# A change to a kernel

A Trainium2 kernel in Tile. Each change is traced through the code before it is run; then its result is given, and at the end why.

## The inputs

From the reference program:

~~~python
D_MODEL = 2048
BATCH = 1
SEQ = 256
DEPTH = 1
HEAD_DIM = 128
A_Q_HEADS = 8
A_KV_HEADS = 2
A_REP = A_Q_HEADS // A_KV_HEADS
WINDOW = 128
BLOCK = 128
B_HEADS = 4
D_FF = 5632
ROPE_THETA = 10000.0
EPS = 1e-6
NEG_INF = -1e30
A_Q = A_Q_HEADS * HEAD_DIM
A_KV = A_KV_HEADS * HEAD_DIM
A_WIDTH = A_Q
B_QK = B_HEADS * 2 * HEAD_DIM
B_V = B_HEADS * 2 * HEAD_DIM
B_WIDTH = B_V
GATE_W = 2 * D_MODEL
W_IN_COLS = A_Q + 2 * A_KV + 2 * B_QK + B_V + GATE_W
SPLITS = tuple(np.cumsum([A_Q, A_KV, A_KV, B_QK, B_QK, B_V, D_MODEL])[:].tolist())
kernel_name = "hybrid_gated_window_gqa_diff_attn_macaron"
_drawn_inputs = setup_inputs
def setup_inputs(seed: int = 0) -> dict:
    key = jax.random.key(seed)
    ks = jax.random.split(key, 24)
    L = DEPTH
    def nrm(k, shape, fan_in):
        return jax.random.normal(k, shape, jnp.float32) * (fan_in ** -0.5)
    def gain(k, dim):
        return 1.0 + 0.05 * jax.random.normal(k, (L, dim), jnp.float32)
    return {
        "x": jax.random.normal(ks[0], (BATCH, SEQ, D_MODEL), jnp.float32),
        "ffn1_pre_g": gain(ks[1], D_MODEL),
        "ffn1_w_gate": nrm(ks[2], (L, D_MODEL, D_FF), D_MODEL),
        "ffn1_w_up": nrm(ks[3], (L, D_MODEL, D_FF), D_MODEL),
        "ffn1_w_down": nrm(ks[4], (L, D_FF, D_MODEL), D_FF),
        "ffn1_post_g": gain(ks[5], D_MODEL),
        "mix_pre_g": gain(ks[6], D_MODEL),
        "w_in": nrm(ks[7], (L, D_MODEL, W_IN_COLS), D_MODEL),
        "gate_bias": 0.01 * jax.random.normal(ks[8], (L, GATE_W), jnp.float32),
        "sink_logit": 0.5 * jax.random.normal(ks[9], (L, A_Q_HEADS), jnp.float32),
        "lambda_q1": 0.1 * jax.random.normal(ks[10], (L, HEAD_DIM), jnp.float32),
        "lambda_k1": 0.1 * jax.random.normal(ks[11], (L, HEAD_DIM), jnp.float32),
        "lambda_q2": 0.1 * jax.random.normal(ks[12], (L, HEAD_DIM), jnp.float32),
        "lambda_k2": 0.1 * jax.random.normal(ks[13], (L, HEAD_DIM), jnp.float32),
        "subln_g": gain(ks[14], 2 * HEAD_DIM),
        "w_proj_a": nrm(ks[15], (L, A_WIDTH, D_MODEL), A_WIDTH),
        "w_proj_b": nrm(ks[16], (L, B_WIDTH, D_MODEL), B_WIDTH),
        "w_out": nrm(ks[17], (L, D_MODEL, D_MODEL), D_MODEL),
        "mix_post_g": gain(ks[18], D_MODEL),
        "ffn2_pre_g": gain(ks[19], D_MODEL),
        "ffn2_w_gate": nrm(ks[20], (L, D_MODEL, D_FF), D_MODEL),
        "ffn2_w_up": nrm(ks[21], (L, D_MODEL, D_FF), D_MODEL),
        "ffn2_w_down": nrm(ks[22], (L, D_FF, D_MODEL), D_FF),
        "ffn2_post_g": gain(ks[23], D_MODEL),
    }
def setup_inputs(seed=0):
    import zlib
    import numpy as np
    out = dict(_drawn_inputs(seed))
    spreads = {}
    factors = {'gate_bias': 8.0, 'sink_logit': 8.0, 'ffn2_post_g': 3.646}
    for name, (base, spread) in spreads.items():
        noise = np.random.default_rng([zlib.crc32(name.encode()), seed]).standard_normal(out[name].shape)
        drawn = base * np.exp(spread * noise) if base else spread * noise
        out[name] = __import__('jax').numpy.asarray(drawn.astype(out[name].dtype))
    for name, factor in factors.items():
        out[name] = (out[name] * factor).astype(out[name].dtype)
    return out
~~~

## The kernel

This version passes the check below. Parts that the changes do not touch are left out, as marked.

~~~python
import math
from contextlib import ExitStack, nullcontext
import numpy as np
import concourse.bass as bass
import concourse.tile as tile
from concourse import mybir
from concourse.masks import make_identity
from concourse._compat import with_exitstack
F32 = mybir.dt.float32
F32R = mybir.dt.float32r
AF = mybir.ActivationFunctionType
ALU = mybir.AluOpType
AX = mybir.AxisListType
P = 128
D = 2048
SEQ = 256
# ... lines 17 to 21 left out
NC = 512
EPS = 1e-6
SCALE = HD ** -0.5
LAM_INIT = 0.8 - 0.6 * math.exp(-0.3 * 0)
NEG = -1e30
OFF_QA, OFF_KV, OFF_QB, OFF_KB, OFF_VB, OFF_GA, OFF_GB = 0, 1024, 1536, 2560, 3584, 4608, 6656
KU = D // (2 * P)
# ... lines 29 to 37 stand in the diff
    ctx: ExitStack,
    tc: tile.TileContext,
    x, ffn1_pre_g, ffn1_w_gate, ffn1_w_up, ffn1_w_down, ffn1_post_g,
    mix_pre_g, w_in, gate_bias, sink_logit, lambda_q1, lambda_k1, lambda_q2,
    lambda_k2, subln_g, w_proj_a, w_proj_b, w_out, mix_post_g,
    ffn2_pre_g, ffn2_w_gate, ffn2_w_up, ffn2_w_down, ffn2_post_g,
    c_rope, c_mask,
    out,
# ... lines 46 to 76 stand in the diff
        return ap.bitcast(F32)
# ... lines 78 to 84 stand in the diff
    ident_r = const.tile([P, P], F32R, name="ident_r")
    sink = const.tile([P, NQ], F32, name="sink")
# ... lines 87 to 89 left out
    gains = t2()[0:16, 0:P]
    nc.scalar.dma_start(gains, ffn1_pre_g[0].rearrange("(k p) -> k p", p=P))
    make_identity(nc, ident)
    warm = t2p.tile([P, NC], mybir.dt.bfloat16, tag="t2", name=nm("warm"))
    nc.vector.memset(warm, 0.0)
    wacc = acc_tile()
    for _ in range(WARM):
# ... lines 97 to 134 stand in the diff
    def mm3(o, lhi, llo, rhi, rlo, first, last):
        nc.tensor.matmul(o, lhi, rhi, start=first, stop=False)
        nc.tensor.matmul(o, llo, rhi, start=False, stop=False)
        nc.tensor.matmul(o, lhi, rlo, start=False, stop=last)
    deferred = []
    ticker = [None]
    def later(fn, n=1):
        deferred.append([n, fn])
    def pump():
        for d in list(deferred):
            d[0] -= 1
            if d[0] <= 0:
                deferred.remove(d)
                d[1]()
        if ticker[0] is not None:
            try:
                next(ticker[0])
            except StopIteration:
                ticker[0] = None
    def drain():
        while deferred or ticker[0] is not None:
            pump()
    def run_block(start, nu, lhs, after, lag=0, pre=None, tail=None):
        acc = [acc_tile(), acc_tile()]
        for i in range(nu + lag):
            if pre is not None:
                if i == 0:
                    pre(0, 0)
                    if not lag:
                        pre(0, 1)
                if i + 1 < nu:
                    pre(i + 1, 0)
                k = i - lag if lag else i + 1
                if 0 <= k < nu:
                    pre(k, 1)
            if tail is not None and i == nu + lag - 1:
                tail(0, 0)
# ... lines 172 to 187 stand in the diff
        nc.vector.tensor_scalar(v, ss, mul, add, ALU.mult, ALU.add)
        r = small(w, tag + "r")
        nc.gpsimd.tensor_tensor(r, v, mhalf.to_broadcast([P, w]) if w > 1 else mhalf, ALU.pow)
        return r
    xT = {}
    upd = {}
    r_pre = [None, None]
    pre_ss = [None, None]
    def make_xT(gi):
        done = set()
        def pre(u, h):
# ... lines 199 to 201 left out
                lo_of.clear()
            done.add((u, h))
# ... lines 204 to 210 stand in the diff
            if h == 0:
                xT[u] = xTp.tile([P, 2, 2, SEQ], F32R, tag="xT", name=nm("xT"))
            t = xT[u][:, :, :, h * P:(h + 1) * P]
            gs = [gT[:, 16 * gi + 2 * u + j:16 * gi + 2 * u + j + 1] for j in range(2)]
            for j in range(2):
                hi_of[h] = nc.scalar.activation(t[:, 0, j, :], tp[:, j, :], AF.Copy, scale=gs[j])
# ... lines 217 to 222 left out
            if u % 2:
                n = u // 2
                def sq():
                    with queued(hi_of[h]):
                        nc.scalar.activation(t2(), x_sb[h][:, n * NC:(n + 1) * NC], AF.Square,
                                             accum_out=pre_ss[h][:, n:n + 1])
# ... lines 229 to 235 stand in the diff
                r_pre[h] = rsqrt_of(s1, 1.0 / D, EPS, "pn")
# ... lines 237 to 267 stand in the diff
        else:
            src = acc
        if n < 3:
            nc.scalar.activation(t2(), src, AF.Square, accum_out=ss[:, n:n + 1])
            nc.vector.tensor_tensor(fv, src, gb, ALU.mult)
            if n == 2:
                nc.vector.reduce_sum(ss[:, 3:4], ss[:, 0:3], axis=AX.X)
                nc.vector.tensor_scalar(ss[:, 3:4], ss[:, 3:4], mul, add, ALU.mult, ALU.add)
        else:
            s1, v = small(1, "q1"), small(1, "qv")
            if add_prev:
                nc.vector.scalar_tensor_tensor(t2(), src, 1.0, src, ALU.mult, ALU.mult, accum_out=s1)
            else:
                nc.scalar.activation(t2(), src, AF.Square, accum_out=s1)
            nc.vector.scalar_tensor_tensor(v, s1, mul, ss[:, 3:4], ALU.mult, ALU.add)
            pw = small(1, "qr")
            pi = nc.gpsimd.tensor_tensor(pw, v, mhalf, ALU.pow)
            if add_prev:
                with queued(pi):
                    nc.gpsimd.tensor_tensor(fv, src, gb, ALU.mult)
# ... lines 288 to 366 stand in the diff
    def constants():
        gains2 = t2()[0:34, 0:P]
# ... lines 369 to 372 left out
        mask_f = t2()[:, 0:256].rearrange("p (a b) -> p a b", b=P)
# ... lines 374 to 389 left out
        def gains_T():
            gtp = tp_tile()
# ... lines 392 to 402 stand in the diff
        nc.vector.tensor_scalar_mul(t, t, r_pre[h])
        roper[h] = t
    def rope_apply(acc, h, nh):
        w = nh * HD
        a, b = t2(), t2()
        av = acc[:, 0:w].rearrange("p (n d) -> p n d", d=HD)
        bv = b[:, 0:w].rearrange("p (n d) -> p n d", d=HD)
        tb = roper[h]
        nc.vector.tensor_tensor(a[:, 0:w].rearrange("p (n d) -> p n d", d=HD), av,
                                tb[:, 0:HD].unsqueeze(1).to_broadcast([P, nh, HD]), ALU.mult)
        for q in range(2):
            o = slice(q * 64, q * 64 + 64)
            i = slice(64 - q * 64, 128 - q * 64)
            nc.vector.tensor_tensor(bv[:, :, o], av[:, :, i],
                                    tb[:, HD + q * 64:HD + q * 64 + 64].unsqueeze(1).to_broadcast([P, nh, 64]), ALU.mult)
        nc.vector.tensor_tensor(a[:, 0:w], a[:, 0:w], b[:, 0:w], ALU.add)
        return a
    def split_v(acc, t, h):
        nc.scalar.activation(t[0], acc, AF.Copy, scale=r_pre[h])
# ... lines 422 to 470 stand in the diff
            self.s, self.h, self.hh = s, h, hh
# ... lines 472 to 481 stand in the diff
            e = t2()
            for c in range(2):
                nc.scalar.activation(e[:, c * 256:c * 256 + 256], sc[:, c, :], AF.Exp, bias=nm_[:, c:c + 1],
                                     scale=SCALE, accum_out=rs[:, c:c + 1])
            nc.vector.reciprocal(rc, rs)
            nc.vector.tensor_mul(rc[:, 1:2], rc[:, 1:2], nlam)
            nc.vector.tensor_scalar_mul(e[:, 256:512], e[:, 256:512], rc[:, 1:2])
# ... lines 489 to 500 stand in the diff
            ss = small(1, "bss")
            nc.scalar.activation(o[:, 256:512], pv, AF.Square, accum_out=ss)
            r = rsqrt_of(ss, 1.0 / 256, EPS, "b")
            nc.vector.tensor_scalar_mul(o[:, 0:256], pv, r)
# ... lines 505 to 514 stand in the diff
                g = gT[:, 48 + j:49 + j]
                nc.scalar.activation(t[:, 0, 2 * hh + j, :], tp[:, j, :], AF.Copy, scale=g)
                nc.vector.scalar_tensor_tensor(t[:, 1, 2 * hh + j, :], tp[:, j, :], g, f32(t[:, 0, 2 * hh + j, :]),
                                               ALU.mult, ALU.subtract)
    class ItemA:
        def __init__(self, h, p):
            self.h, self.p = h, p
        def s0(self):
# ... lines 523 to 529 stand in the diff
                mm3(sc[:, i, :], q[:, 0, qi, :], q[:, 1, qi, :], kva["k"][:, 0, g, :], kva["k"][:, 1, g, :], True, False)
                nc.tensor.matmul(sc[:, i, mb * P:(mb + 1) * P], ident_r, mask_r[:, h, :], start=False, stop=True)
            mx, nm_, rs, rc, d = (small(2, t) for t in ("mx", "nm", "rs", "rc", "d"))
            hs = slice(2 * p, 2 * p + 2)
            nc.vector.reduce_max(mx, sc, axis=AX.X)
            nc.vector.scalar_tensor_tensor(nm_, mx, -SCALE, nsink[:, hs], ALU.mult, ALU.min)
            nc.vector.tensor_tensor(d, nm_, sink[:, hs], ALU.add)
            e = t2()
            for i in range(2):
                nc.scalar.activation(e[:, i * 256:i * 256 + 256], sc[:, i, :], AF.Exp, bias=nm_[:, i:i + 1],
                                     scale=SCALE, accum_out=rs[:, i:i + 1])
            es = small(2, "es")
            nc.scalar.activation(es, d, AF.Exp)
            nc.vector.tensor_tensor(rs, rs, es, ALU.add)
            nc.vector.reciprocal(rc, rs)
            for i in range(2):
# ... lines 546 to 559 stand in the diff
            pv = at_tile()[:, 0, :]
# ... lines 561 to 571 stand in the diff
        def s3(self):
            pass
    def pipeline(items, offs):
        n = len(items)
        for t in range(n + offs[-1]):
            for st, o in enumerate(offs):
# ... lines 578 to 630 stand in the diff
def _constants():
    inv = np.float32(10000.0) ** (-np.arange(0, HD, 2, dtype=np.float32) / np.float32(HD))
    ang = np.arange(SEQ, dtype=np.float32)[:, None] * inv[None, :].astype(np.float32)
# ... lines 634 to 639 left out
def kernel(**inputs):
# ... lines 641 to 646 left out
    for name, a in named:
        a = np.ascontiguousarray(a)
        arrays[f"in_{name}"] = a
        args.append(nc.dram_tensor(f"in_{name}", a.shape, mybir.dt.from_np(a.dtype), kind="ExternalInput").ap())
    args.append(nc.dram_tensor("out_0", (1, SEQ, D), F32, kind="ExternalOutput").ap())
# ... lines 652 to 655 left out
~~~

## The check

Each version is built for the chip and then run in the instruction-level simulator with its race detector on. The run must end, and the outputs must be finite and agree with the reference within bounds. A version can fail by a data race, a semaphore race, a deadlock, NaN or inf, wrong values, a read of memory that it has not written, or a refusal by the build. The simulator fills memory that was never written with NaN and refuses most reads of bytes that still belong to an earlier tile. Tile gives a tile its slot at its first write; tiles of one tag take their slots in the order in which the code first writes them, while other ready work may be reordered; a deadlock over slots is found when the kernel is built.

## Change 1, to the kernel above

~~~diff
--- before.py
+++ after.py
@@ -29,9 +29,9 @@
 LAG = 2
 LAG_END = 3
 LA = 2
-SP0, SP1 = 3, 3
-PACE0 = 5
+NS = 2
 AHEAD = 2
+PARTS = ((0, 3), (3, 7), (7, 11))
 WARM = 7
 @with_exitstack
 def encoder_layer(
@@ -46,31 +46,33 @@
 ):
     nc = tc.nc
     const = ctx.enter_context(tc.tile_pool(name="const", bufs=1))
-    xpool = ctx.enter_context(tc.tile_pool(name="xpool", bufs=1))
-    rawp = ctx.enter_context(tc.tile_pool(name="rawp", bufs=4))
-    wp = ctx.enter_context(tc.tile_pool(name="wp", bufs=10))
-    g4p = ctx.enter_context(tc.tile_pool(name="g4p", bufs=20))
+    rawp = ctx.enter_context(tc.tile_pool(name="rawp", bufs=3))
+    wp = ctx.enter_context(tc.tile_pool(name="wp", bufs=6))
+    bigp = ctx.enter_context(tc.tile_pool(name="bigp", bufs=10))
     xTp = ctx.enter_context(tc.tile_pool(name="xTp", bufs=KU))
-    t2p = ctx.enter_context(tc.tile_pool(name="t2p", bufs=6))
-    bcp = ctx.enter_context(tc.tile_pool(name="bcp", bufs=2))
+    t2p = ctx.enter_context(tc.tile_pool(name="t2p", bufs=8))
     sm = ctx.enter_context(tc.tile_pool(name="sm", bufs=4))
-    accp = ctx.enter_context(tc.tile_pool(name="accp", bufs=4, space=bass.MemoryType.PSUM))
-    tpp = ctx.enter_context(tc.tile_pool(name="tpp", bufs=2, space=bass.MemoryType.PSUM))
-    atp = ctx.enter_context(tc.tile_pool(name="atp", bufs=2, space=bass.MemoryType.PSUM))
+    accp = ctx.enter_context(tc.tile_pool(name="accp", bufs=7, space=bass.MemoryType.PSUM))
+    tpp = ctx.enter_context(tc.tile_pool(name="tpp", bufs=1, space=bass.MemoryType.PSUM))
+    drp = ctx.enter_context(tc.tile_pool(name="drp", bufs=1, space=bass.MemoryType.DRAM))
     uid = [0]
     def nm(s):
         uid[0] += 1
         return f"{s}_{uid[0]}"
     def acc_tile():
         return accp.tile([P, NC], F32, tag="acc", name=nm("acc"))
-    def tp_tile():
+    flip = [0]
+    def tp_tile(alt=False):
+        flip[0] ^= 1
+        if alt and flip[0]:
+            return accp.tile([P, 4, P], F32, tag="acc", name=nm("tpa"))
         return tpp.tile([P, 4, P], F32, tag="tp", name=nm("tp"))
     def at_tile():
-        return atp.tile([P, 2, 256], F32, tag="at", name=nm("at"))
-    def t2():
-        return t2p.tile([P, NC], F32, tag="t2", name=nm("t2"))
-    def g4(shape, dt=F32R):
-        return g4p.tile([P] + shape, dt, tag="g4", name=nm("g4"))
+        return accp.tile([P, 2, 256], F32, tag="acc", name=nm("at"))
+    def t2(dt=F32):
+        return t2p.tile([P, NC], dt, tag="t2", name=nm("t2"))
+    def big(shape, dt=F32R):
+        return bigp.tile([P] + shape, dt, tag="big", name=nm("big"))
     def small(w, tag):
         return sm.tile([P, w], F32, tag=tag, name=nm(tag))
     def f32(ap):
@@ -78,7 +80,8 @@
     x_in = x[0]
     out_v = out[0]
     ident = const.tile([P, P], F32, name="ident")
-    x_sb = [xpool.tile([P, D], F32, name=f"x_sb{h}") for h in range(2)]
+    x_sb = [None, None]
+    x_dram = [drp.tile([P, D], F32, name=f"x_dram{h}") for h in range(2)]
     gT = const.tile([P, 50], F32, name="gT")
     rope = const.tile([P, 2, 256], F32, name="rope")
     mask_r = const.tile([P, 2, P], F32R, name="mask_r")
@@ -97,38 +100,68 @@
         nc.tensor.matmul(wacc, warm[:, 0:P], warm, start=True, stop=True)
     nc.gpsimd.memset(mhalf, -0.5)
     units = []
-    def add_block(w, r0, nu, c0):
+    def add_units(w, r0, rows, c0, kinds):
         start = len(units)
-        for u in range(nu):
-            units.append(w[r0 + 256 * u:r0 + 256 * u + 256, c0:c0 + NC])
+        r = r0
+        for k in kinds:
+            n, c = (512, NC) if k == "T" else (256, 2 * NC)
+            units.append((k, w[r:r + n, c0:c0 + c]))
+            r += n
+        assert r == r0 + rows
         return start
+    def add_tall(w, r0, rows, c0):
+        return add_units(w, r0, rows, c0, "T" * (rows // 512))
+    def add_wide(w, r0, rows, c0, ns=0):
+        return add_units(w, r0, rows, c0, "S" * ns + "N" * (rows // 256 - ns)), "S" * ns + "N" * (rows // 256 - ns)
     loaded, emitted = {}, {}
     spill, paced = set(), set()
     lo_of, hi_of = {}, {}
     def queued(ins):
         return nullcontext() if ins is None else tc.issue_after(ins.ins)
+    def load_unit(k, js=None):
+        kind, src = units[k]
+        if k not in loaded:
+            loaded[k] = rawp.tile([P, 4, NC], F32, tag="raw", name=nm("raw"))
+        raw = loaded[k]
+        if kind == "T":
+            src = src.rearrange("(j p) c -> p j c", p=P)
+            for j in js if js is not None else (slice(0, 4),):
+                nc.sync.dma_start(raw[:, j, :], src[:, j, :])
+        elif kind == "N":
+            nc.sync.dma_start(raw.rearrange("p (j c) w -> p j (c w)", c=2),
+                              src.rearrange("(j p) c -> p j c", p=P))
+        else:
+            v = raw.rearrange("p (c j) w -> p j c w", j=2)
+            for j in range(2):
+                nc.sync.dma_start(v[:, 1 - j], src[j * P:(j + 1) * P, :].rearrange("p (c w) -> p c w", c=2))
     def load_upto(i):
         for k in range(len(loaded), min(i + 1, len(units))):
-            loaded[k] = rawp.tile([P, 2, NC], F32, tag="raw", name=nm("raw"))
-            c = units[k].shape[1]
-            dst = loaded[k].rearrange("p a b -> p (a b)").rearrange("p (j c) -> p j c", c=c)
-            src = units[k].rearrange("(j p) c -> p j c", p=P)
-            for j in range(2) if k == 0 else (slice(None),):
-                nc.sync.dma_start(dst[:, j], src[:, j])
+            load_unit(k)
     def emit_upto(i):
         for k in range(len(emitted), min(i + 1, len(units))):
             load_upto(k)
-            raw = loaded[k]
-            if k in spill:
-                hi, lo = g4([2, NC]), g4([2, NC])
-            else:
-                hi = wp.tile([P, 2, NC], F32R, tag="w", name=nm("whi"))
-                lo = wp.tile([P, 2, NC], F32R, tag="w", name=nm("wlo"))
-            for j in range(2) if k == 0 else (slice(0, 2),):
-                nc.scalar.copy(hi[:, j], raw[:, j])
+            raw, kind = loaded[k], units[k][0]
+            def pair(pool=None):
+                if pool is None:
+                    return [wp.tile([P, 4, NC], F32R, tag="w", name=nm("w")) for _ in range(2)]
+                return [big([4, NC]), big([4, NC])]
+            def split(hi, lo, sl):
+                nc.scalar.copy(hi[:, sl], raw[:, sl])
                 with queued(lo_of.get(0) if k in paced else None):
-                    nc.vector.tensor_tensor(lo[:, j], raw[:, j], f32(hi[:, j]), ALU.subtract)
-            emitted[k] = (hi, lo)
+                    nc.vector.tensor_tensor(lo[:, sl], raw[:, sl], f32(hi[:, sl]), ALU.subtract)
+            hi, lo = pair("big" if k in spill else None)
+            if kind != "S":
+                for j in [slice(i, i + 1) for i in range(4)] if k == 0 else [slice(0, 4)]:
+                    split(hi, lo, j)
+                emitted[k] = (hi, lo)
+                continue
+            split(hi, lo, slice(0, 3))
+            nc.vector.tensor_tensor(raw[:, 1::2], raw[:, 1:3], raw[:, 3:4].to_broadcast([P, 2, NC]), ALU.add)
+            nc.vector.tensor_tensor(raw[:, 2], raw[:, 2], raw[:, 1], ALU.add)
+            nc.vector.tensor_tensor(raw[:, 0], raw[:, 0], raw[:, 2], ALU.add)
+            thi, tlo = pair("big")
+            split(thi, tlo, slice(0, 4))
+            emitted[k] = (hi, lo, thi, tlo)
     def weights(k):
         emit_upto(k + LA)
         return emitted[k]
@@ -172,16 +205,64 @@
             for h, u in ((0, i), (1, i - lag)):
                 if not 0 <= u < nu:
                     continue
-                whi, wlo = weights(start + u)
+                whi, wlo = weights(start + u // 2)
                 t = lhs(u, h)
                 for j in range(2):
-                    mm3(acc[h], t[:, 0, j, :], t[:, 1, j, :], whi[:, j, :], wlo[:, j, :],
+                    q = 2 * (u % 2) + j
+                    mm3(acc[h], t[:, 0, j, :], t[:, 1, j, :], whi[:, q, :], wlo[:, q, :],
                         u == 0 and j == 0, u == nu - 1 and j == 1)
                 if u == nu - 1:
-                    after(h, acc[h])
+                    after(h, 0, acc[h])
+            if i % 2:
+                pump()
+    def mm3s(o, t, w, q, first, last, skip=False):
+        nc.tensor.matmul(o, t[0], w[0][:, q, :], start=first, stop=False, skip_group_check=skip)
+        nc.tensor.matmul(o, t[1], w[0][:, q, :], start=False, stop=False, skip_group_check=skip)
+        nc.tensor.matmul(o, t[0], w[1][:, q, :], start=False, stop=last, skip_group_check=skip)
+    def run_wide(block, lhs, forms, after):
+        start, kinds = block
+        ns = kinds.count("S")
+        bank = {}
+        for u, kind in enumerate(kinds):
+            w = weights(start + u)
+            if kind == "S":
+                t = lhs(u, 0), lhs(u, 1)
+                a11, a12, a22 = [(t[h][:, 0, j, :], t[h][:, 1, j, :]) for h, j in ((0, 0), (0, 1), (1, 1))]
+                fm = forms(u)
+                s1, s2, s3, s4 = [(fm[:, 0, i, :], fm[:, 1, i, :]) for i in range(4)]
+                ops = {"P1": (a11, w[0:2], 1), "P2": (a12, w[0:2], 0), "P3": (s4, w[0:2], 2),
+                       "Q5": (s1, w[2:4], 1), "P7": (s3, w[2:4], 3), "P6": (s2, w[2:4], 2), "Q4": (a22, w[2:4], 0)}
+                order = ("P1", "P2", "P6", "Q5", "P3", "P7", "Q4") if u == ns - 1 else \
+                    ("P1", "P2", "P3", "Q5", "P7", "P6", "Q4")
+                for o in order:
+                    if u == 0:
+                        bank[o] = acc_tile()
+                    mm3s(bank[o], *ops[o], u == 0, u == ns - 1)
+                if u == ns - 1:
+                    a, u2, v = t2(), t2(), t2()
+                    nc.scalar.copy(a, bank["P1"])
+                    nc.vector.tensor_tensor(bank["P2"], bank["P2"], a, ALU.add)
+                    nc.vector.tensor_tensor(u2, bank["P6"], a, ALU.add)
+                    nc.vector.tensor_tensor(v, bank["Q5"], u2, ALU.subtract)
+                    nc.vector.tensor_tensor(bank["P3"], bank["P3"], v, ALU.add)
+                    nc.vector.tensor_tensor(u2, bank["P7"], u2, ALU.add)
+                    nc.vector.tensor_tensor(bank["P1"], bank["Q5"], u2, ALU.subtract)
+                    nc.vector.tensor_tensor(bank["Q4"], bank["Q4"], u2, ALU.add)
+            else:
+                if u == 0:
+                    bank.update(zip(("P2", "P3", "P1", "Q4"), [acc_tile() for _ in range(4)]))
+                order = (("P2", 0, 0), ("P3", 0, 1), ("P1", 1, 1), ("Q4", 1, 0)) if ns else \
+                    (("P2", 0, 0), ("P3", 0, 1), ("Q4", 1, 0), ("P1", 1, 1))
+                for o, h, c in order:
+                    t = lhs(u, h)
+                    for j in range(2):
+                        mm3s(bank[o], (t[:, 0, j, :], t[:, 1, j, :]), w, 2 * j + c,
+                             u == 0 and j == 0, u == len(kinds) - 1 and j == 1, ns > 0)
+                    if u == len(kinds) - 1:
+                        after(h, c, bank[o])
             pump()
-    def quad(t, u):
-        return t[:, :, 2 * (u % 2):2 * (u % 2) + 2, :]
+    def half_of(t, u, h):
+        return t[:, :, 2 * (u % 2):2 * (u % 2) + 2, h * P:(h + 1) * P]
     def rsqrt_of(ss, mul, add, tag):
         w = ss.shape[-1]
         v = small(w, tag + "v")
@@ -204,7 +285,7 @@
             if h in upd:
                 with queued(lo_of.get((u - AHEAD, h))):
                     upd[h](u)
-            tp = tp_tile()
+            tp = tp_tile(True)
             for j in range(2):
                 k = 2 * u + j
                 nc.tensor.transpose(tp[:, j, :], x_sb[h][:, k * P:(k + 1) * P], ident)
@@ -229,7 +310,7 @@
                 if n == 3:
                     sq()
                 else:
-                    later(sq, 2)
+                    later(sq, 1)
             if u == KU - 1:
                 s1 = small(1, "pn1")
                 nc.vector.reduce_sum(s1, pre_ss[h], axis=AX.X)
@@ -237,31 +318,56 @@
         return pre
     def lhs_x(u, h):
         return xT[u][:, :, :, h * P:(h + 1) * P]
-    def split_T(src, n, name_shape):
-        tp = tp_tile()
+    def lhs_of(d, off=0):
+        return lambda u, h: half_of(d[(off + u) // 2], off + u, h)
+    xS = {}
+    def make_forms(ns):
+        for u in range(ns):
+            if u % 2 == 0:
+                fb = big([2, 2, 4, P])
+            xf, sf = t2().rearrange("p (j t) -> p j t", j=2), t2().rearrange("p (f t) -> p f t", f=4)
+            nc.vector.tensor_tensor(xf, f32(xT[u][:, 0]), f32(xT[u][:, 1]), ALU.add)
+            a11, a12, a21, a22 = xf[:, 0, 0:P], xf[:, 1, 0:P], xf[:, 0, P:2 * P], xf[:, 1, P:2 * P]
+            nc.vector.tensor_tensor(sf[:, 0], a21, a22, ALU.subtract)
+            nc.vector.tensor_tensor(sf[:, 1], sf[:, 0], a11, ALU.subtract)
+            nc.vector.tensor_tensor(sf[:, 2], a11, a21, ALU.subtract)
+            nc.vector.tensor_tensor(sf[:, 3], sf[:, 1], a12, ALU.add)
+            xS[u] = fb[:, u % 2]
+            nc.scalar.copy(xS[u][:, 0], sf)
+            nc.vector.tensor_tensor(xS[u][:, 1], sf, f32(xS[u][:, 0]), ALU.subtract)
+    def split_T(src, n, hi, lo, alt=False):
+        tp = tp_tile(alt)
         for j in range(n):
             nc.tensor.transpose(tp[:, j, :], src[:, j * P:(j + 1) * P], ident)
-        t = g4(name_shape)
-        nc.scalar.copy(t[:, 0, :, :], tp[:, 0:n, :])
-        nc.vector.tensor_tensor(t[:, 1, :, :], tp[:, 0:n, :], f32(t[:, 0, :, :]), ALU.subtract)
-        return t
+        nc.scalar.copy(hi, tp[:, 0:n, :])
+        nc.vector.tensor_tensor(lo, tp[:, 0:n, :], f32(hi), ALU.subtract)
+    def split_T4(src, t, h, alt=False):
+        split_T(src, 4, t[:, 0, :, h * P:(h + 1) * P], t[:, 1, :, h * P:(h + 1) * P], alt)
     def load_bc(src):
-        t = bcp.tile([P, NC], F32, tag="bc", name=nm("bc"))
+        t = t2()
         nc.sync.dma_start(t, src.partition_broadcast(P))
         return t
     def post_norm(f, r, h, final):
         def add_cols(c0, w):
             nc.vector.scalar_tensor_tensor(
-                x_sb[h][:, c0:c0 + w], f[h][c0 // (2 * NC)][:, c0 % (2 * NC):c0 % (2 * NC) + w],
-                r, x_sb[h][:, c0:c0 + w], ALU.mult, ALU.add)
+                x_sb[h][:, c0:c0 + w], f[h][:, c0:c0 + w], r, x_sb[h][:, c0:c0 + w], ALU.mult, ALU.add)
         if final:
             for c0, w in ((0, NC), (NC, NC), (2 * NC, NC), (3 * NC, NC // 2), (3 * NC + NC // 2, NC // 2)):
                 add_cols(c0, w)
                 nc.sync.dma_start(out_v[h * P:(h + 1) * P, c0:c0 + w], x_sb[h][:, c0:c0 + w])
         else:
-            upd[h] = lambda u: add_cols(u * 256, 256)
+            def step(u):
+                add_cols(u * 256, 256)
+                if u % 4 == 3:
+                    c = slice((u - 3) * 256, (u + 1) * 256)
+                    nc.gpsimd.dma_start(x_dram[h][:, c], x_sb[h][:, c])
+            upd[h] = step
+    def reload_x(src):
+        for h in range(2):
+            x_sb[h] = big([D], F32)
+            nc.gpsimd.dma_start(x_sb[h], src[h])
     def finish_f(acc, f, gb, ss, h, n, add_prev, mul, add, final):
-        fv = f[h][n // 2][:, (n % 2) * NC:(n % 2) * NC + NC]
+        fv = f[h][:, n * NC:(n + 1) * NC]
         if add_prev:
             nc.vector.tensor_tensor(fv, acc, fv, ALU.add)
             src = fv
@@ -288,79 +394,108 @@
             else:
                 nc.vector.tensor_tensor(fv, src, gb, ALU.mult)
             post_norm(f, pw, h, final)
-    def ffn(post_g, pre, plan, lag, final, tail):
+    def ffn(post_g, pre, plan, lag, final, tail, x_src):
         hT = {}
-        f = [[g4([2 * NC], F32) for _ in range(2)] for _ in range(2)]
+        f = [None, None]
         ss = [small(4, f"fss{h}") for h in range(2)]
-        def lhs_h(off):
-            return lambda u, h: quad(hT[(off + u) // 2, h], off + u)
-        for half, (c_lo, c_hi) in enumerate(((0, 6), (6, 11))):
+        def gate_up(c0, run_gate, run_up):
+            s = {}
+            def gate_after(h, c, acc):
+                s[h, c] = t2()
+                nc.scalar.activation(s[h, c], acc, AF.Silu, scale=r_pre[h])
+            def up_after(h, c, acc):
+                hh = t2()
+                nc.vector.scalar_tensor_tensor(hh, acc, r_pre[h], s[h, c], ALU.mult, ALU.mult)
+                def tr():
+                    if c0 + c not in hT:
+                        hT[c0 + c] = big([2, 4, SEQ])
+                    split_T4(hh, hT[c0 + c], h)
+                later(tr, 1)
+            run_gate(gate_after)
+            run_up(up_after)
+        for part, (c_lo, c_hi) in enumerate(PARTS):
             for c in range(c_lo, c_hi):
-                s = [None, None]
-                def gate_after(h, acc, s=s):
-                    s[h] = t2()
-                    nc.scalar.activation(s[h], acc, AF.Silu, scale=r_pre[h])
-                def up_after(h, acc, s=s, c=c):
-                    hh = t2()
-                    nc.vector.scalar_tensor_tensor(hh, acc, r_pre[h], s[h], ALU.mult, ALU.mult)
-                    def tr():
-                        hT[c, h] = split_T(hh, 4, [2, 4, P])
-                    later(tr, 1)
-                run_block(plan["gate"][c], KU, lhs_x, gate_after, lag if c == 0 else 0, pre if c == 0 else None)
-                run_block(plan["up"][c], KU, lhs_x, up_after)
-            nu = 2 * (c_hi - c_lo)
-            for n in range(4):
-                gb = load_bc(post_g[0, n * NC:(n + 1) * NC]) if half == 1 else None
-                last = half == 1 and n == 3
-                def down_after(h, acc, n=n, gb=gb, last=last, half=half):
-                    if half == 0:
-                        nc.scalar.copy(f[h][n // 2][:, (n % 2) * NC:(n % 2) * NC + NC], acc)
-                        return
-                    finish_f(acc, f, gb, ss[h], h, n, True, 4.0 / D, 4.0 * EPS, final)
-                run_block(plan["down"][half][n], nu, lhs_h(2 * c_lo), down_after, (LAG_END if final else LAG) if last else 0,
-                          tail=tail if last else None)
+                if c == 0:
+                    gate_up(0, lambda a: run_block(plan["gate"][0], KU, lhs_x, a, lag, pre),
+                            lambda a: run_block(plan["up"][0], KU, lhs_x, a))
+                    make_forms(NS)
+                elif c % 2:
+                    gate_up(c, lambda a: run_wide(plan["gate"][c], lhs_x, xS.get, a),
+                            lambda a: run_wide(plan["up"][c], lhs_x, xS.get, a))
+            xlast = part == len(PARTS) - 1
+            def down_after(h, c, acc, n, gb):
+                if part == 0:
+                    if f[h] is None:
+                        f[h] = big([D], F32)
+                    nc.scalar.copy(f[h][:, (n + c) * NC:(n + c + 1) * NC], acc)
+                elif not xlast:
+                    fv = f[h][:, (n + c) * NC:(n + c + 1) * NC]
+                    nc.vector.tensor_tensor(fv, acc, fv, ALU.add)
+                else:
+                    finish_f(acc, f, gb[c], ss[h], h, n + c, True, 4.0 / D, 4.0 * EPS, final)
+            lhs = lhs_of(hT, 2 * c_lo)
+            for n in (0, 2):
+                if xlast and n == 2:
+                    reload_x(x_src)
+                    for i in range(2):
+                        gb = [load_bc(post_g[0, (n + i) * NC:(n + i + 1) * NC])]
+                        run_block(plan["down"][part, n + i], 2 * (c_hi - c_lo), lhs,
+                                  lambda h, c, acc, i=i, gb=gb: down_after(h, c, acc, 2 + i, gb),
+                                  (LAG_END if final else LAG) if i else 0, tail=tail if i else None)
+                else:
+                    gb = [load_bc(post_g[0, i * NC:(i + 1) * NC]) for i in range(2)] if xlast else None
+                    run_wide(plan["down"][part, n], lhs, None, lambda h, c, acc: down_after(h, c, acc, n, gb))
     def plan_ffn(w_gate, w_up, w_down):
-        pl = {"gate": {}, "up": {}, "down": [[], []]}
-        for half, (c_lo, c_hi) in enumerate(((0, 6), (6, 11))):
+        pl = {"gate": {}, "up": {}, "down": {}}
+        for part, (c_lo, c_hi) in enumerate(PARTS):
             for c in range(c_lo, c_hi):
-                pl["gate"][c] = add_block(w_gate[0], 0, KU, c * NC)
-                pl["up"][c] = add_block(w_up[0], 0, KU, c * NC)
-            for n in range(4):
-                pl["down"][half].append(add_block(w_down[0], c_lo * NC, 2 * (c_hi - c_lo), n * NC))
+                if c == 0:
+                    pl["gate"][0] = add_tall(w_gate[0], 0, D, 0)
+                    pl["up"][0] = add_tall(w_up[0], 0, D, 0)
+                elif c % 2:
+                    pl["gate"][c] = add_wide(w_gate[0], 0, D, c * NC, NS)
+                    pl["up"][c] = add_wide(w_up[0], 0, D, c * NC, NS)
+            r0, rows = c_lo * NC, (c_hi - c_lo) * NC
+            pl["down"][part, 0] = add_wide(w_down[0], r0, rows, 0)
+            if part < len(PARTS) - 1:
+                pl["down"][part, 2] = add_wide(w_down[0], r0, rows, 2 * NC)
+            else:
+                for n in (2, 3):
+                    pl["down"][part, n] = add_tall(w_down[0], r0, rows, n * NC)
         return pl
     wi = w_in[0]
     plan1 = plan_ffn(ffn1_w_gate, ffn1_w_up, ffn1_w_down)
     pm = {}
-    for s in range(2):
-        pm["kb", s] = add_block(wi, 0, KU, OFF_KB + s * NC)
-        pm["qb", s] = add_block(wi, 0, KU, OFF_QB + s * NC)
-        pm["vb", s] = add_block(wi, 0, KU, OFF_VB + s * NC)
-    pm["kv"] = add_block(wi, 0, KU, OFF_KV)
-    for s in range(2):
-        pm["qa", s] = add_block(wi, 0, KU, OFF_QA + s * NC)
-    for n in range(4):
-        pm["ga", n] = add_block(wi, 0, KU, OFF_GA + n * NC)
-        pm["gb", n] = add_block(wi, 0, KU, OFF_GB + n * NC)
-        pm["pb", n] = add_block(w_proj_b[0], 0, 4, n * NC)
-        pm["pa", n] = add_block(w_proj_a[0], 0, 4, n * NC)
-    for n in range(4):
-        pm["wo", n] = add_block(w_out[0], 0, KU, n * NC)
+    pm["kv"] = add_tall(wi, 0, D, OFF_KV)
+    for key, off in (("kb", OFF_KB), ("qb", OFF_QB), ("vb", OFF_VB), ("ga0", OFF_GA), ("qa", OFF_QA),
+                     ("gb0", OFF_GB), ("ga2", OFF_GA + 2 * NC)):
+        pm[key] = add_wide(wi, 0, D, off)
+    for n in (0, 2):
+        if n:
+            pm["gb2"] = add_wide(wi, 0, D, OFF_GB + 2 * NC)
+        pm["pb", n] = add_wide(w_proj_b[0], 0, 1024, n * NC)
+        pm["pa", n] = add_wide(w_proj_a[0], 0, 1024, n * NC)
+    pm["wo", 0] = add_wide(w_out[0], 0, D, 0)
+    for n in (2, 3):
+        pm["wo", n] = add_tall(w_out[0], 0, D, n * NC)
     plan2 = plan_ffn(ffn2_w_gate, ffn2_w_up, ffn2_w_down)
-    for b in (pm["kb", 0], plan2["gate"][0]):
-        spill.update(range(b - SP0, b + SP1))
-        paced.update(range(b + PACE0, b + KU))
-    spill.update((len(units) - 3, len(units) - 2))
+    for b in (pm["kv"], plan2["gate"][0]):
+        spill.add(b)
+        paced.add(b + 3)
     def load_x(h, c0, c1):
         nc.sync.dma_start(x_sb[h][:, c0:c1], x_in[h * P:(h + 1) * P, c0:c1])
+    for h in range(2):
+        x_sb[h] = big([D], F32)
     load_x(0, 0, 256)
-    load_upto(0)
+    load_unit(0, (0, 1))
     load_x(1, 0, 256)
+    load_unit(0, (2, 3))
     for h in range(2):
         load_x(h, 256, 1024)
     load_upto(1)
     for h in range(2):
         load_x(h, 1024, 2048)
-    load_upto(3)
+    load_upto(2)
     gtp = tp_tile()
     nc.tensor.transpose(gtp[:, 0, 0:16], gains, ident[0:16, 0:16])
     nc.vector.tensor_copy(gT[:, 0:16], gtp[:, 0, 0:16])
@@ -392,11 +527,11 @@
             nc.tensor.transpose(gtp[:, 0, 0:34], gains2, ident[0:34, 0:34])
             nc.vector.tensor_copy(gT[:, 16:50], gtp[:, 0, 0:34])
             nc.vector.tensor_scalar_mul(gT[:, 48:50], gT[:, 48:50], 1.0 - LAM_INIT)
-        later(gains_T, 8)
-    later(constants, 8)
+        later(gains_T, 4)
+    later(constants, 4)
     pres = [make_xT(i) for i in range(3)]
     pres[0](0, 0)
-    ffn(ffn1_post_g, pres[0], plan1, 0, False, pres[1])
+    ffn(ffn1_post_g, pres[0], plan1, 0, False, pres[1], [x_in[h * P:(h + 1) * P, :] for h in range(2)])
     roper = {}
     def rope_tables(h):
         t = rope[:, h, :]
@@ -422,49 +557,36 @@
         nc.vector.scalar_tensor_tensor(t[1], acc, r_pre[h], f32(t[0]), ALU.mult, ALU.subtract)
     kbT, qbT, vb, qaT, oaT, obT = {}, {}, {}, {}, {}, {}
     kva = {}
-    def k_after(s):
-        def after(h, acc):
-            if h == 0:
-                for i in range(2):
-                    kbT[s, i] = g4([2, 2, 256])
-            if h not in roper:
-                rope_tables(h)
+    def k_after(h, c, acc):
+        a = rope_apply(acc, h, 4)
+        def tr():
+            if c not in kbT:
+                kbT[c] = big([2, 4, SEQ])
+            split_T4(a, kbT[c], h, True)
+        later(tr, 1)
+    def q_after(dst):
+        def after(h, c, acc):
             a = rope_apply(acc, h, 4)
             def tr():
-                tp = tp_tile()
-                for j in range(4):
-                    nc.tensor.transpose(tp[:, j, :], a[:, j * P:(j + 1) * P], ident)
-                for i in range(2):
-                    o = kbT[s, i][:, :, :, h * P:(h + 1) * P]
-                    nc.scalar.copy(o[:, 0], tp[:, 2 * i:2 * i + 2, :])
-                    nc.vector.tensor_tensor(o[:, 1], tp[:, 2 * i:2 * i + 2, :], f32(o[:, 0]), ALU.subtract)
+                if c not in dst:
+                    dst[c] = big([2, 4, SEQ])
+                split_T4(a, dst[c], h, True)
             later(tr, 1)
         return after
-    def q_after(dst, s):
-        def after(h, acc):
-            a = rope_apply(acc, h, 4)
-            def tr():
-                dst[s, h] = split_T(a, 4, [2, 4, P])
-            later(tr, 1)
-        return after
-    def v_after(s):
-        def after(h, acc):
-            vb[s, h] = g4([2, NC])
-            split_v(acc, (vb[s, h][:, 0, :], vb[s, h][:, 1, :]), h)
-        return after
-    def kv_after(h, acc):
+    def v_after(h, c, acc):
+        if c not in vb:
+            vb[c] = big([2, 2, NC])
+        split_v(acc, (vb[c][:, h, 0, :], vb[c][:, h, 1, :]), h)
+    def kv_after(h, c, acc):
         if h == 0:
-            kva["k"] = g4([2, 2, 256])
-            kva["v"] = g4([2, 2, 256])
+            t = big([2, 2, 2, 256])
+            kva["k"], kva["v"] = t[:, 0], t[:, 1]
+        rope_tables(h)
         split_v(acc[:, 256:512], (kva["v"][:, 0, h, :], kva["v"][:, 1, h, :]), h)
         a = rope_apply(acc, h, 2)
         def tr():
-            tp = tp_tile()
-            for j in range(2):
-                nc.tensor.transpose(tp[:, j, :], a[:, j * P:(j + 1) * P], ident)
             o = kva["k"][:, :, :, h * P:(h + 1) * P]
-            nc.scalar.copy(o[:, 0], tp[:, 0:2, :])
-            nc.vector.tensor_tensor(o[:, 1], tp[:, 0:2, :], f32(o[:, 0]), ALU.subtract)
+            split_T(a, 2, o[:, 0], o[:, 1], True)
         later(tr, 1)
     class ItemB:
         def __init__(self, s, h, hh):
@@ -472,10 +594,10 @@
         def s0(self):
             s, h, hh = self.s, self.h, self.hh
             sc = at_tile()
-            q, k = qbT[s, h], kbT[s, hh]
+            q, k = qbT[s][:, :, :, h * P:(h + 1) * P], kbT[s]
             for c in range(2):
                 ci = 2 * hh + c
-                mm3(sc[:, c, :], q[:, 0, ci, :], q[:, 1, ci, :], k[:, 0, c, :], k[:, 1, c, :], True, True)
+                mm3(sc[:, c, :], q[:, 0, ci, :], q[:, 1, ci, :], k[:, 0, ci, :], k[:, 1, ci, :], True, True)
             mx, nm_, rs, rc = (small(2, t) for t in ("mx", "nm", "rs", "rc"))
             nc.vector.reduce_max(mx, sc, axis=AX.X)
             nc.vector.tensor_scalar_mul(nm_, mx, -SCALE)
@@ -489,12 +611,13 @@
             nc.vector.scalar_tensor_tensor(e[:, 0:256], e[:, 0:256], rc[:, 0:1], e[:, 256:512], ALU.mult, ALU.add)
             self.e = e
         def s1(self):
-            self.aT = split_T(self.e, 2, [2, 2, P])
+            self.aT = t2(F32R).rearrange("p (a b c) -> p a b c", a=2, b=2)
+            split_T(self.e, 2, self.aT[:, 0], self.aT[:, 1], True)
         def s2(self):
             s, h, hh = self.s, self.h, self.hh
             pv = at_tile()[:, 0, :]
             for kt in range(2):
-                v = vb[s, kt]
+                v = vb[s][:, kt]
                 mm3(pv, self.aT[:, 0, kt, :], self.aT[:, 1, kt, :], v[:, 0, hh * 256:hh * 256 + 256],
                     v[:, 1, hh * 256:hh * 256 + 256], kt == 0, kt == 1)
             o = t2()
@@ -505,10 +628,10 @@
             self.o = o
         def s3(self):
             s, h, hh = self.s, self.h, self.hh
-            if hh == 0:
-                obT[s, h] = g4([2, 4, P])
-            t = obT[s, h]
-            tp = tp_tile()
+            if s not in obT:
+                obT[s] = big([2, 4, SEQ])
+            t = obT[s][:, :, :, h * P:(h + 1) * P]
+            tp = tp_tile(True)
             for j in range(2):
                 nc.tensor.transpose(tp[:, j, :], self.o[:, j * P:(j + 1) * P], ident)
             for j in range(2):
@@ -523,7 +646,7 @@
             h, p = self.h, self.p
             g = p // 2
             sc = at_tile()
-            q = qaT[g, h]
+            q = qaT[g][:, :, :, h * P:(h + 1) * P]
             mb = 1 - h
             for i in range(2):
                 qi = (2 * p + i) % 4
@@ -546,14 +669,13 @@
                 nc.vector.tensor_scalar_mul(e[:, i * 256:i * 256 + 256], e[:, i * 256:i * 256 + 256], rc[:, i:i + 1])
             self.e = e
         def s1(self):
-            tp = tp_tile()
+            tp = tp_tile(True)
             for kt in range(2):
                 for i in range(2):
                     nc.tensor.transpose(tp[:, 2 * kt + i, :], self.e[:, i * 256 + kt * P:i * 256 + kt * P + P], ident)
-            t = g4([2, 4, P])
-            nc.scalar.copy(t[:, 0], tp)
-            nc.vector.tensor_tensor(t[:, 1], tp, f32(t[:, 0]), ALU.subtract)
-            self.pT = t
+            self.pT = [t2(F32R).rearrange("p (a b) -> p a b", b=P) for _ in range(2)]
+            nc.scalar.copy(self.pT[0], tp)
+            nc.vector.tensor_tensor(self.pT[1], tp, f32(self.pT[0]), ALU.subtract)
         def s2(self):
             h, p = self.h, self.p
             g = p // 2
@@ -561,11 +683,11 @@
             v = kva["v"]
             for kt in range(2):
                 mm3(pv, v[:, 0, kt, g * P:(g + 1) * P], v[:, 1, kt, g * P:(g + 1) * P],
-                    self.pT[:, 0, 2 * kt:2 * kt + 2, :], self.pT[:, 1, 2 * kt:2 * kt + 2, :], kt == 0, kt == 1)
-            if p % 2 == 0:
-                oaT[g, h] = g4([2, 4, P])
+                    self.pT[0][:, 2 * kt:2 * kt + 2, :], self.pT[1][:, 2 * kt:2 * kt + 2, :], kt == 0, kt == 1)
+            if g not in oaT:
+                oaT[g] = big([2, 4, SEQ])
             j = 2 * (p % 2)
-            t = oaT[g, h]
+            t = oaT[g][:, :, :, h * P:(h + 1) * P]
             pvv = pv.rearrange("p (i q) -> p i q", q=P)
             nc.scalar.copy(t[:, 0, j:j + 2, :], pvv)
             nc.vector.tensor_tensor(t[:, 1, j:j + 2, :], pvv, f32(t[:, 0, j:j + 2, :]), ALU.subtract)
@@ -578,53 +700,64 @@
                 if 0 <= t - o < n:
                     getattr(items[t - o], f"s{st}")()
             yield
-    offs = (0, 2, 4, 6)
-    for s in range(2):
-        run_block(pm["kb", s], KU, lhs_x, k_after(s), LAG if s == 0 else 0, pres[1] if s == 0 else None)
-        run_block(pm["qb", s], KU, lhs_x, q_after(qbT, s))
-        run_block(pm["vb", s], KU, lhs_x, v_after(s))
-        drain()
-        ticker[0] = pipeline([ItemB(s, h, hh) for h in range(2) for hh in range(2)], offs)
-    run_block(pm["kv"], KU, lhs_x, kv_after)
-    for s in range(2):
-        run_block(pm["qa", s], KU, lhs_x, q_after(qaT, s))
+    run_block(pm["kv"], KU, lhs_x, kv_after, LAG, pres[1])
+    run_wide(pm["kb"], lhs_x, None, k_after)
+    run_wide(pm["qb"], lhs_x, None, q_after(qbT))
+    run_wide(pm["vb"], lhs_x, None, v_after)
     drain()
-    ticker[0] = pipeline([ItemA(h, p) for h in range(2) for p in range(4)], (0, 2, 4))
+    ticker[0] = pipeline([ItemB(s, h, hh) for s in range(2) for h in range(2) for hh in range(2)], (0, 1, 2, 3))
+    gates = {}
+    def gate_block(key, off, n):
+        bb = [load_bc(gate_bias[0, off + (n + i) * NC:off + (n + i + 1) * NC]) for i in range(2)]
+        def after(h, c, acc):
+            t = t2()
+            nc.vector.scalar_tensor_tensor(t, acc, r_pre[h], bb[c], ALU.mult, ALU.add)
+            if key not in gates:
+                gates[key] = big([2, 2, NC], F32)
+            nc.scalar.activation(gates[key][:, c, h, :], t, AF.Sigmoid)
+        run_wide(pm[f"{key}{n}"], lhs_x, None, after)
     mT = {}
-    for n in range(4):
-        gates = {}
-        for key, off in (("ga", 0), ("gb", D)):
-            bb = load_bc(gate_bias[0, off + n * NC:off + (n + 1) * NC])
-            def g_after(h, acc, key=key, bb=bb):
-                t = t2()
-                nc.vector.scalar_tensor_tensor(t, acc, r_pre[h], bb, ALU.mult, ALU.add)
-                if h == 0:
-                    gates[key] = g4([2, NC], F32)
-                nc.scalar.activation(gates[key][:, h, :], t, AF.Sigmoid)
-            run_block(pm[key, n], KU, lhs_x, g_after)
-        if n == 0:
-            drain()
-        mb_ = [None, None]
-        def pb_after(h, acc):
-            nc.vector.tensor_tensor(gates["gb"][:, h, :], acc, gates["gb"][:, h, :], ALU.mult)
-        def pa_after(h, acc, n=n):
+    def merge(n):
+        ga, gb = gates.pop("ga"), gates.pop("gb")
+        def pb_after(h, c, acc):
+            nc.vector.tensor_tensor(gb[:, c, h, :], acc, gb[:, c, h, :], ALU.mult)
+        def pa_after(h, c, acc):
             m = t2()
-            nc.vector.tensor_tensor(m, acc, gates["ga"][:, h, :], ALU.mult)
-            nc.vector.tensor_tensor(m, m, gates["gb"][:, h, :], ALU.add)
+            nc.vector.tensor_tensor(m, acc, ga[:, c, h, :], ALU.mult)
+            nc.vector.tensor_tensor(m, m, gb[:, c, h, :], ALU.add)
             def tr():
-                mT[n, h] = split_T(m, 4, [2, 4, P])
+                if n + c not in mT:
+                    mT[n + c] = big([2, 4, SEQ])
+                split_T4(m, mT[n + c], h, True)
             later(tr, 1)
-        run_block(pm["pb", n], 4, lambda u, h: quad(obT[u // 2, h], u), pb_after)
-        run_block(pm["pa", n], 4, lambda u, h: quad(oaT[u // 2, h], u), pa_after)
-    f = [[g4([2 * NC], F32) for _ in range(2)] for _ in range(2)]
+        run_wide(pm["pb", n], lhs_of(obT), None, pb_after)
+        run_wide(pm["pa", n], lhs_of(oaT), None, pa_after)
+    gate_block("ga", 0, 0)
+    run_wide(pm["qa"], lhs_x, None, q_after(qaT))
+    drain()
+    ticker[0] = pipeline([ItemA(h, p) for h in range(2) for p in range(4)], (0, 1, 2))
+    gate_block("gb", D, 0)
+    ga0, gb0 = gates.pop("ga"), gates.pop("gb")
+    gate_block("ga", 0, 2)
+    drain()
+    ga2 = gates.pop("ga")
+    gates.update(ga=ga0, gb=gb0)
+    merge(0)
+    gates["ga"] = ga2
+    gate_block("gb", D, 2)
+    merge(2)
+    f = [big([D], F32) for _ in range(2)]
     ss = [small(4, f"fss{h}") for h in range(2)]
-    for n in range(4):
-        gb = load_bc(mix_post_g[0, n * NC:(n + 1) * NC])
-        def o_after(h, acc, n=n, gb=gb):
-            finish_f(acc, f, gb, ss[h], h, n, False, 1.0 / D, EPS, False)
-        run_block(pm["wo", n], KU, lambda u, h: quad(mT[u // 2, h], u), o_after, LAG if n == 3 else 0,
-                  tail=pres[2] if n == 3 else None)
-    ffn(ffn2_post_g, pres[2], plan2, LAG, True, None)
+    def o_after(h, c, acc, n, gb):
+        finish_f(acc, f, gb[c], ss[h], h, n + c, False, 1.0 / D, EPS, False)
+    gb = [load_bc(mix_post_g[0, n * NC:(n + 1) * NC]) for n in range(2)]
+    run_wide(pm["wo", 0], lhs_of(mT), None, lambda h, c, acc: o_after(h, c, acc, 0, gb))
+    reload_x(x_dram)
+    for n in (2, 3):
+        gbn = [load_bc(mix_post_g[0, n * NC:(n + 1) * NC])]
+        run_block(pm["wo", n], KU, lhs_of(mT), lambda h, c, acc, n=n, gbn=gbn: o_after(h, c, acc, n, gbn),
+                  LAG if n == 3 else 0, tail=pres[2] if n == 3 else None)
+    ffn(ffn2_post_g, pres[2], plan2, LAG, True, None, x_dram)
 _INS = ['x', 'ffn1_pre_g', 'ffn1_w_gate', 'ffn1_w_up', 'ffn1_w_down', 'ffn1_post_g', 'mix_pre_g', 'w_in', 'gate_bias',
         'sink_logit', 'lambda_q1', 'lambda_k1', 'lambda_q2', 'lambda_k2', 'subln_g', 'w_proj_a', 'w_proj_b', 'w_out',
         'mix_post_g', 'ffn2_pre_g', 'ffn2_w_gate', 'ffn2_w_up', 'ffn2_w_down', 'ffn2_post_g']
~~~

### Trace

1. Hunks in order.
- Constants: SP0, SP1 and PACE0 go; NS=2 and PARTS=((0,3),(3,7),(7,11)) arrive.
- Pools: xpool, g4p, bcp, atp go. rawp 3, wp 6, `bigp` 10, t2p 8, accp 7 banks, tpp 1 bank, DRAM pool `drp`. Tag "acc" also serves `at_tile` and alternate `tp_tile`.
- Units: kinds T (512x512), N and S (256x1024), all in raw `[4, NC]`.
- `run_block` indexes `u // 2`, pumps on odd i. New `run_wide`, seven products over seven banks.
- `make_forms`, `split_T4`, `reload_x`, `x_dram`; FFN in three parts.
- Mixer reordered: kv, kb, qb, vb, ga0, qa, gb0, ga2, merge 0, gb2, merge 2, wo. Items use t2 and big tiles.

2. SBUF. Before: x 16, raw 4x4=16, w 10x4=40, g4 20x4=80, xT 32, t2 6x2=12, bc 2x2=4, sum 200 KiB. After: raw 3x8=24, w 6x8=48, big 10x8=80, xT 32, t2 8x2=16, sum 200 KiB. Const and small pools gain no tile in the printed lines. In bytes both are 204800, so the total does not grow. PSUM is 7+1=8 banks of 2 KiB, all eight.

3. Is the S layout consistent? `v = raw.rearrange("p (c j) w -> p j c w", j=2)` puts element (j,c) in slot 2c+j, and row block j goes to `v[:, 1 - j]`. So raw = [B21, B11, B22, B12]. `split(hi, lo, slice(0, 3))` writes slots 0 to 2; P1 reads q=1, P2 q=0, P3 q=2. Slot 3 of that pair stays unwritten, and no product reads it.

4. Next, `raw[:, 1::2] = raw[:, 1:3] + raw[:, 3:4]`: slot 1 = B11+B12, slot 3 = B22+B12. Output overlaps input. The first run writes slot 1 from 1 and 3, the second writes slot 3 from 2 and 3; each element is read before it is overwritten, and slot 3 is untouched in the first run. fp32 `tensor_tensor` is the 1x mode in the Trainium skill's VectorE page, so the stream is not split in halves. Then slot 2 = B11+B12+B22 and slot 0 = B11+B12+B21+B22. Closed.

5. Does the algebra give C? Forms: s1=A21-A22, s2=s1-A11, s3=A11-A21, s4=s2+A12.
- P2+P1 = A12B21+A11B11 = C11.
- Q5-(P6+P1) = A11(B12+B22)-(A21-A22)B22; adding P3=s4·B22 leaves A11B12+A12B22 = C12.
- u2 = P7+P6+P1 = A21B11-A22(B11+B12+B22).
- Q5-u2 = A21B12+A22B22 = C22, stored in P1.
- Q4+u2 = A21B11+A22B21 = C21.
The N order maps P2(0,0), P3(0,1), P1(1,1), Q4(1,0), which agrees.

6. Can N units accumulate onto banks that VectorE rewrote? Each bank began with `start=True` on all 512 columns, so its bits are set. The Trainium skill's PSUM page says VectorE writes leave them alone, and a matmul without the clear adds where the bit is set. N units 2 to 7 use start False, with `skip_group_check` true. Nothing else clears the bank while the tile lives. P1 is copied to `a` before it is overwritten, tracked by access. Every vector instruction there has one PSUM input and fp32 output. Closed.

7. PSUM slots: a wide S block asks for seven banks. Previous accumulators are released by their `after` readers, earlier in the code; FFN transposes of hh use `tp_tile()` without alt, so bank "tp". Mixer wide blocks hold 4, leaving 3 for sc, pv and alternate tp, each freed within its stage. Alternate tp in `make_xT` meets `run_block`, which holds 2. No circular need.

8. Big slots, ten. FFN part 0: hT 3, fb 1, S weights 4, x_sb dead after gate 0. Part 1 at gate c=5: hT 2, f 2, fb 1, S 4 = 9. Crossing into part 2, last down unit: hT6, f 2, fb 1, S 4 = 8, older hT already read. Last down: hT 4, f 2, x_sb 2, spilled kv unit 2 = at most 10. Mixer: kva 1, kbT 2, qbT 2, vb 2, obT 2, ga 1 = at most 10; qaT comes after the ItemB ticker ends (11 ticks, 8 in ga0, 3 in qa). With ItemA: kva 1, obT 2, qaT 2, oaT 2, ga0, gb0 = 9. merge(2): obT 2, oaT 2, mT 4, ga2, gb2 = at most 10. wo: mT 4, f 2, x_sb 2, spill 2 = at most 10. It always fits.

9. w slots: at lag 2, entering unit k emits k+2 while h=1 still reads k-1, four pairs against three. Does this lock? The pending k-1 matmuls need xT from `pre`, or hT or mT, and banks already held; they need nothing of k+2. The split merely waits. The first unit of kv and of the second gate is in big as well.

10. t2 slots, eight. Up block S: s 4, a, u2, v = 7. ItemB tick: at most 5 plus bb 2 = 7. ItemA tick: e 2, pT 4, bb 2 = 8. qa end: four a plus b, ticker finished. Fits.

11. Are deferred tiles ready? `up_after` queues tr with n=1 and `run_wide` pumps right after the four afters. `run_block` pumps on odd i: lag 0 ends at 7, lag 2 at 9. LAG_END ends at i=10 without a pump, but nothing is deferred there. `hT`, `qaT`, `mT` exist before use; `constants` runs on pump 4, `gains_T` four later.

12. Emission order equals plan order: kv, kb, qb, vb, ga0, qa, gb0, ga2, pb0, pa0, gb2, pb2, pa2, wo. Parts start at rows 0, 1536, 3584, with 6, 8, 8 half-K steps; `lhs_of(hT, 2*c_lo)` gives chunks 0-2, 3-6, 7-10.

13. x through DRAM: `step` stores columns 0:1024 at u=3 and 1024:2048 at u=7, both halves before `reload_x(x_dram)`. The DMA page warns that a queue gives no order between write and read; `x_dram` is a pool tile, so accesses to it carry tracked waits. First FFN reloads from `x_in`, still the residual. Old x_sb readers (`sq`, transposes) are emitted before the list entry changes. Closed.

14. Weighed: no fault was followed to a failure. The riskiest access is N matmuls adding onto VectorE-written banks, closed by `start` only at u == 0 and bits that stay set. Remaining risk is slot pressure at up to ten. The forecast is a pass.

Verdict before the run: it passes the check (chance of passing: 83 in 100).

### Result

The version passed the check. It also gave the right result on a Trainium2 chip.

## Why change 1 passed

A near version read memory that it had not written, or went out of bounds:

~~~text
RuntimeError: Attempt to read data for sbuf tensor pns0_12_140 (id: 23) accessed memory that's partially uninitialized
~~~

From that version to this one:

~~~diff
--- before.py
+++ after.py
@@ -216,6 +216,8 @@
             if i % 2:
                 pump()
-    def mm3s(o, t, w, q, first, last):
-        mm3(o, t[0], t[1], w[0][:, q, :], w[1][:, q, :], first, last)
+    def mm3s(o, t, w, q, first, last, skip=False):
+        nc.tensor.matmul(o, t[0], w[0][:, q, :], start=first, stop=False, skip_group_check=skip)
+        nc.tensor.matmul(o, t[1], w[0][:, q, :], start=False, stop=False, skip_group_check=skip)
+        nc.tensor.matmul(o, t[0], w[1][:, q, :], start=False, stop=last, skip_group_check=skip)
     def run_wide(block, lhs, forms, after):
         start, kinds = block
@@ -256,5 +258,5 @@
                     for j in range(2):
                         mm3s(bank[o], (t[:, 0, j, :], t[:, 1, j, :]), w, 2 * j + c,
-                             u == 0 and j == 0, u == len(kinds) - 1 and j == 1)
+                             u == 0 and j == 0, u == len(kinds) - 1 and j == 1, ns > 0)
                     if u == len(kinds) - 1:
                         after(h, c, bank[o])
@@ -309,5 +311,5 @@
                     sq()
                 else:
-                    later(sq, 2)
+                    later(sq, 1)
             if u == KU - 1:
                 s1 = small(1, "pn1")
~~~

The riskiest place is the deferred sum of squares. `sq` writes column n of `pre_ss[h]`. For n = 0, 1 and 2 it waits in `later`, while `reduce_sum(s1, pre_ss[h])` reads the tile at once when `u == KU - 1`, that is u = 7.

Change 1 makes `run_block` pump only under `if i % 2`. For h = 0, `pre(5, 0)` runs in trip i = 4 and `pre(7, 0)` in trip i = 6. Only the pump of i = 5 falls between them. With `later(sq, 1)` that single pump issues column 2, and n = 3 runs directly, so all four columns are written before the read. Half 1 at lag 2 also fits: u = 5 comes in i = 7, whose pump issues `sq`, and the reduction follows in i = 9.

The near version kept `later(sq, 2)`. The pump of i = 5 only lowers its count to 1, and the reduction in i = 6 reads column 2 unwritten. Column 1, queued in i = 2, is issued by the pumps of i = 3 and 5. This matches the message: a "partially uninitialized" tile named `pns0`, likely the `pre_ss` of half 0, whose allocation is left out.

The old kernel could use 2 because it pumped every trip, in i = 4 and i = 5. The rule that memory must be written before it is read comes from the stated check and the message; the counts come from the code.

The trace in hindsight. The pass forecast was right, but no step closes the place where the near version broke. Step 11 came closest: it counted the pumps on odd i, yet applied them to `tr`, `constants` and `gains_T`, not to `sq` and the reduction at u = 7. Step 13 names `sq` only as a reader of `x_sb`.

Recounting confirms 200 KiB before and after, the seven-product algebra, and at most ten live big tiles at the tightest points. The result settles the doubt about slots in steps 8 to 10, and the sums onto rewritten banks in step 6, the latter on the chip too. Step 13's tracked waits on `x_dram` rested on how the builder treats a DRAM pool tile, not on a printed line.

To carry over. When a change makes the loop pump deferred work less often, recount for every `later(fn, n)` the pumps between queueing and the first read of what it writes, including reads issued directly rather than deferred.
